# A change to a kernel

A Trainium2 kernel in Tile for eight cores. Each change is traced through the code before it is run; then its result is given, and at the end why.

## The inputs

From the reference program:

~~~python
D_MODEL = 1024
BATCH = 1
SEQ = 1024
DEPTH = 1
D_MIX = D_MODEL
CONV_CH = D_MIX // 2
CONV_GROUPS = 8
N_HEADS = 8
HEAD_DIM = 64
ATT_CH = N_HEADS * HEAD_DIM
CONV_WIDTH = 31
GRID_W = 64
MAX_KH = 8
KW = 16
EPS = 1e-6
PROJ_OUT = 3 * CONV_CH + 4 * ATT_CH
kernel_name = "hybrid_conformer_conv_natten_block"
_first_inputs = setup_float32
_narrow_inputs = setup_float32
_drawn_inputs = setup_float32
def setup_float32(seed: int = 0) -> dict:
    key = jax.random.key(0)
    ks = jax.random.split(key, 16)
    f32 = jnp.float32
    nrm = lambda k, s: jax.random.normal(k, s, f32)
    return {
        "x": nrm(ks[0], (BATCH, SEQ, D_MODEL)),
        "ln_g": 1.0 + 0.01 * nrm(ks[1], (DEPTH, D_MODEL)),
        "w_in": nrm(ks[2], (DEPTH, D_MODEL, PROJ_OUT)) * D_MODEL ** -0.5,
        "b_in": 0.01 * nrm(ks[3], (DEPTH, PROJ_OUT)),
        "dw_w": nrm(ks[4], (DEPTH, CONV_WIDTH, CONV_CH)) * CONV_WIDTH ** -0.5,
        "dw_b": 0.01 * nrm(ks[5], (DEPTH, CONV_CH)),
        "cln_g": 1.0 + 0.01 * nrm(ks[6], (DEPTH, CONV_CH)),
        "cln_b": 0.01 * nrm(ks[7], (DEPTH, CONV_CH)),
        "pw_w": nrm(ks[8], (DEPTH, CONV_CH, CONV_CH)) * CONV_CH ** -0.5,
        "pw_b": 0.01 * nrm(ks[9], (DEPTH, CONV_CH)),
        "rpb": 0.02 * nrm(ks[10], (DEPTH, N_HEADS, 2 * MAX_KH - 1, 2 * KW - 1)),
        "gn_conv_g": 1.0 + 0.01 * nrm(ks[11], (DEPTH, CONV_CH)),
        "gn_att_g": 1.0 + 0.01 * nrm(ks[12], (DEPTH, ATT_CH)),
        "w_out": nrm(ks[13], (DEPTH, D_MIX, D_MODEL)) * D_MIX ** -0.5,
        "final_g": 1.0 + 0.01 * nrm(ks[14], (D_MODEL,)),
    }
def setup_float32(seed=0):
    import zlib
    import numpy as np
    out = dict(_first_inputs(seed))
    spreads = {}
    factors = {'ln_g': 5.827,
     'dw_b': 29.293,
     'cln_g': 62.635,
     'cln_b': 64.0,
     'pw_b': 45.797,
     'rpb': 8.0,
     'gn_conv_g': 62.548,
     'gn_att_g': 64.0,
     'final_g': 33.043,
     'b_in': 6.355}
    for name, (base, spread) in spreads.items():
        noise = np.random.default_rng([zlib.crc32(name.encode()), seed]).standard_normal(out[name].shape)
        drawn = base * np.exp(spread * noise) if base else spread * noise
        out[name] = __import__('jax').numpy.asarray(drawn.astype(out[name].dtype))
    for name, factor in factors.items():
        out[name] = (out[name] * factor).astype(out[name].dtype)
    return out
def setup_float32(seed=0):
    out = dict(_narrow_inputs(seed))
    wider = {'cln_g': 8.97,
     'cln_b': 9.09,
     'pw_b': 8.93,
     'gn_conv_g': 8.89,
     'gn_att_g': 9.11,
     'final_g': 6.47}
    for name, times in wider.items():
        mean = out[name].mean()
        out[name] = (mean + times * (out[name] - mean)).astype(out[name].dtype)
    return out
def setup_float32(seed=0):
    import zlib
    import numpy as np
    out = dict(_drawn_inputs(seed))
    spreads = {}
    factors = {}
    for name, (base, spread) in spreads.items():
        noise = np.random.default_rng([zlib.crc32(name.encode()), seed]).standard_normal(out[name].shape)
        drawn = base * np.exp(spread * noise) if base else spread * noise
        out[name] = __import__('jax').numpy.asarray(drawn.astype(out[name].dtype))
    for name, factor in factors.items():
        out[name] = (out[name] * factor).astype(out[name].dtype)
    return out
def setup_inputs():
    return {k: jnp.asarray(v).astype(jnp.bfloat16) for k, v in setup_float32(0).items()}
~~~

## The kernel

This version passes the check below. Lines that stand in the diff are not repeated here, as marked.

~~~python
from concourse import mybir, bass
from concourse.replica_groups import logical_to_physical_core_id, get_dma_mask_from_physical
AF = mybir.ActivationFunctionType
ALU = mybir.AluOpType
BF = mybir.dt.bfloat16
F32 = mybir.dt.float32
EPS = 1e-6
EIGHT = ("core_a", "core_b", "hbm")
MASK = 30000.0
def input_shard_spec():
    return {
        "x": (None, EIGHT, None),
        "dw_w": (None, None, EIGHT),
        "dw_b": (None, EIGHT),
        "gn_att_g": (None, EIGHT),
        "gn_conv_g": (None, EIGHT),
        "rpb": (None, EIGHT, None, None),
    }
def kernel(tc, ins, outs):
    nc = tc.nc
    out = outs[0]
    with tc.sbuf_pool(name="sbuf", bufs=1) as sb, tc.psum_pool(name="ps", bufs=8) as pp:
        _body(tc, nc, ins, out, sb, pp)
def _body(tc, nc, ins, out, sb, pp):
    V, S, G, T = nc.vector, nc.scalar, nc.gpsimd, nc.tensor
    cnt = [0]
    def psf():
        cnt[0] += 1
        return pp.tile([128, 512], F32, name=f"ps{cnt[0]}", tag="ps")
    def psb():
        cnt[0] += 1
        return pp.tile([128, 1024], BF, name=f"ps{cnt[0]}", tag="ps")
    def st(shape, dt, name):
        return sb.tile(shape, dt, name=name)
    def ts(out, in0, s1, s2, op0, op1=None, eng=V):
        if op1 is None:
            eng.tensor_scalar(out=out, in0=in0, scalar1=s1, scalar2=None, op0=op0)
        else:
            eng.tensor_scalar(out=out, in0=in0, scalar1=s1, scalar2=s2, op0=op0, op1=op1)
    def tt(out, in0, in1, op, eng=V):
        eng.tensor_tensor(out=out, in0=in0, in1=in1, op=op)
    hn = [st([128, 2, 8, 128], BF, f"hn{i}") for i in range(4)]
    hm = [st([128, 2, 128], BF, f"hm{i}") for i in range(4)]
    uR = st([128, 4, 128], BF, "uR")
    zR = st([128, 4, 128], BF, "zR")
    yA = [st([128, 4, 64], BF, f"yA{w}") for w in range(2)]
# ... lines 47 to 94 stand in the diff
        ones512 = st([128, 128], BF, "ones512")
        V.memset(ones512[:], 1.0 / 512)
        rm = st([128, 12], BF, "rm")
        V.memset(rm[:], MASK)
        for p in range(4):
# ... lines 100 to 105 stand in the diff
        ssb = st([128, 1], F32, "ssb")
        ss = st([128, 1], F32, "ss")
        rstd = st([128, 1], F32, "rstd")
        S.activation(junk[:], xs[:, 512:1024], AF.Square, accum_out=ssa[:])
        V.tensor_tensor_reduce(out=junk2[:], in0=xs[:, 0:512], in1=xs[:, 0:512], scale=1.0, scalar=0.0, op0=ALU.mult, op1=ALU.add, accum_out=ssb[:])
# ... lines 111 to 156 stand in the diff
        pps = psb()
# ... lines 158 to 178 stand in the diff
        V.tensor_copy(dt_[:], di[:])
        cm = [st([128, 48], BF, f"cm{w}") for w in range(2)]
        for w in range(2):
            o1 = (ALU.is_lt, -8.5) if w == 0 else (ALU.is_gt, 7.5)
            o2 = (ALU.is_gt, 7.5) if w == 0 else (ALU.is_lt, -8.5)
            esl = slice(24, 48) if w == 0 else slice(0, 24)
            tmp = st([128, 24], BF, f"cmt{w}")
            ts(cm[w][:], dt_[:], o1[1], MASK, o1[0], ALU.mult)
            ts(tmp[:], dt_[:, esl], o2[1], MASK, o2[0], ALU.mult)
            tt(cm[w][:, esl], cm[w][:, esl], tmp[:], ALU.add)
        NK = [384, 512, 512, 384]
        OFF = [0, 384, 896, 1408]
        D0 = [4, 0, 0, 0]
        DN = [8, 12, 12, 8]
# ... lines 193 to 199 stand in the diff
        V.tensor_copy(pair[:, 0:64], id2[:])
        V.tensor_copy(pair[:, 64:128], id2[:])
        bd = st([128, 8, 16], BF, "bd")
# ... lines 203 to 216 stand in the diff
            be = 40 if w == 0 else 0
            for j in range(4):
                src = gr if j in (1, 2) else gt
                n = DN[j]
                d = slice(D0[j], D0[j] + n)
                nA = n * 32
                tt(tb[w][:, OFF[j]:OFF[j] + nA].rearrange("p (r c) -> p r c", c=32), src[:, d, 8:40],
                   cm[w][:, 8:40].unsqueeze(1).to_broadcast([128, n, 32]), ALU.add)
# ... lines 225 to 320 stand in the diff
            S.activation(rr[:], lr[:], AF.Exp, scale=-0.5)
            oz = st([64, 512], BF, f"oz{w}")
            tt(oz[:].rearrange("p (r c) -> p r c", c=32), a[0:64, :].rearrange("p (r c) -> p r c", c=32),
               zs[0:64, :].rearrange("p (r c) -> p r c", c=64)[:, :, 32 * w:32 * w + 32], ALU.mult)
            yT = st([64, 512], BF, f"yT{w}")
            tt(yT[:], oz[:], rr[:], ALU.mult)
# ... lines 327 to 379 stand in the diff
            ct[name] = st([128, 4, 128], dt, name)
            return ct[name]
        def bc4(ap):
            return ap.unsqueeze(1).to_broadcast([128, 4, 128])
        def ct1():
            mu = psf()
            for j in range(4):
                T.matmul(mu[:, 0:128], ones512[:], uR[:, j, :], start=(j == 0), stop=(j == 3))
            tt(t4("cent")[:], uR[:], bc4(mu[:, 0:128]), ALU.subtract)
            tt(t4("cent2")[:], ct["cent"][:], ct["cent"][:], ALU.mult)
        def ct2():
            vr = psf()
            for j in range(4):
# ... lines 393 to 422 stand in the diff
            lg = st([128, 128], F32, "lg")
            S.activation(lg[:], gs[:, 0:128], AF.Ln, bias=eps[:])
            rg = st([128, 128], BF, "rg")
            S.activation(rg[:], lg[:], AF.Exp, scale=-0.5)
            rgv = rg[:].rearrange("p (r w c) -> p w r c", r=2, w=2)
            for w in range(2):
# ... lines 429 to 446 stand in the diff
            fp = psf()
            T.matmul(fp[:, 0:1], pair[:], fs[:], start=True, stop=True)
            fr = st([128, 1], F32, f"fr{w}")
# ... lines 450 to 507 stand in the diff
~~~

## The check

Each version is built for the chip and then run in the instruction-level simulator with its race detector on. The run must end, and the outputs must be finite and agree with the reference within bounds. A version can fail by a data race, a semaphore race, a deadlock, NaN or inf, wrong values, a read of memory that it has not written, or a refusal by the build. The simulator fills memory that was never written with NaN and refuses most reads of bytes that still belong to an earlier tile. Tile gives a tile its slot at its first write; tiles of one tag take their slots in the order in which the code first writes them, while other ready work may be reordered; a deadlock over slots is found when the kernel is built.

## Change 1, to the kernel above

~~~diff
--- before.py
+++ after.py
@@ -47,48 +47,51 @@
     ev = [st([128, 8, 512], BF, f"ev{w}") for w in range(2)]
     mine = [st([128, 512], BF, f"mine{w}") for w in range(2)]
     with tc.manual_schedule(), tc.collective(replica_groups=[list(range(8))],
-                                             shared_outs=[t[:] for t in hn + [uR, zR] + yA + ev], sems=10) as cc:
+                                             shared_outs=[t[:] for t in hn + [uR, zR] + yA + ev], sems=12) as cc:
         xs = st([128, 1024], BF, "xs")
         nc.sync.dma_start(out=xs[:, 0:512], in_=ins["x"][0, :, 0:512])
         nc.scalar.dma_start(out=xs[:, 512:1024], in_=ins["x"][0, :, 512:1024])
+        S.preload_act_table_set("natural_log_exp_and_others")
         rp = st([15, 31], BF, "rp")
-        NROW = 44
+        NROW = 48
         prow = st([NROW, 128], BF, "prow")
         lrow = st([8, 128], BF, "lrow")
         V.memset(prow[:], 0.0)
-        nc.scalar.dma_start(out=lrow[:], in_=ins["ln_g"][0].rearrange("(k p) -> k p", p=128))
-        nc.scalar.dma_start(out=rp[:], in_=ins["rpb"][0, 0])
-        nc.scalar.dma_start(out=prow[11:42, 0:64], in_=ins["dw_w"][0])
-        S.preload_act_table_set("natural_log_exp_and_others")
+        nc.sync.dma_start(out=rp[:], in_=ins["rpb"][0, 0])
+        nc.sync.dma_start(out=lrow[:], in_=ins["ln_g"][0].rearrange("(k p) -> k p", p=128))
         pid = nc.sync.partition_id()
         csl = bass.ds(pid * 64, 64)
         wv = ins["w_in"][0].rearrange("(k p) (b c) -> p k b c", p=128, b=7)
         wqkv = st([128, 8, 192], BF, "wqkv")
         wab = st([128, 8, 128], BF, "wab")
         wz = st([128, 8, 128], BF, "wz")
-        for b in range(3):
-            nc.sync.dma_start(out=wqkv[:, :, 64 * b:64 * b + 64], in_=wv[:, :, 3 + b, csl])
-        nc.sync.dma_start(out=prow[0:7, 0:64], in_=ins["b_in"][0].rearrange("(b c) -> b c", b=7)[:, csl])
-        for b in range(2):
-            nc.sync.dma_start(out=wab[:, :, 64 * b:64 * b + 64], in_=wv[:, :, b, csl])
-        for i, nm in enumerate(("dw_b", "gn_att_g", "gn_conv_g")):
-            nc.sync.dma_start(out=prow[7 + i:8 + i, 0:64], in_=ins[nm][0:1])
+        pid2 = nc.scalar.partition_id()
+        csl2 = bass.ds(pid2 * 64, 64)
+        E = nc.dram_tensor("rpb_pad", [16, 80], BF)
+        rpp = st([16, 80], BF, "rpp")
+        V.memset(rpp[:], MASK)
+        nc.sync.dma_start(out=wab[:, :, 64:128], in_=wv[:, :, 1, csl])
+        warm = st([128, 512], BF, "warm")
+        V.memset(warm[:], 0.0)
+        def heat(n):
+            wp = psf()
+            for _ in range(n):
+                T.matmul(wp[:], warm[:, 0:128], warm[:], start=True, stop=True)
+        heat(7)
         ident = st([128, 128], BF, "ident")
         G.memset(ident[:], 1.0)
         G.affine_select(out=ident[:], in_=ident[:], pattern=[[-1, 128]], compare_op=ALU.is_equal, fill=0.0, base=0, channel_multiplier=1)
         flip = st([128, 4, 32], BF, "flip")
         G.memset(flip[:], 1.0)
-        G.affine_select(out=flip[:], in_=flip[:], pattern=[[-32, 4], [1, 32]], compare_op=ALU.is_equal, fill=0.0, base=-31, channel_multiplier=1)
+        G.affine_select(out=flip[:], in_=flip[:], pattern=[[32, 4], [1, 32]], compare_op=ALU.is_equal, fill=0.0, base=-127, channel_multiplier=1)
         di = st([128, 48], mybir.dt.int32, "di")
         for p in range(4):
             G.iota(di[32 * p:32 * p + 32, :], pattern=[[1, 48]], base=-8, channel_multiplier=-1)
         eps = st([128, 1], F32, "eps")
         V.memset(eps[:], EPS)
-        rpp = st([15, 80], BF, "rpp")
-        V.memset(rpp[:], MASK)
         u2 = st([128, 528], BF, "u2")
         V.memset(u2[:, 0:8], 0.0)
-        V.memset(u2[:, 519:528], 0.0)
+        V.memset(u2[:, 520:528], 0.0)
         m2 = st([128, 128], BF, "m2")
         V.memset(m2[0:64, :], 1.0 / 64)
         V.memset(m2[64:128, :], EPS / 64)
@@ -100,6 +103,14 @@
             V.memset(rm[32 * p:32 * p + 32, p:p + 8], 0.0)
         vp = st([128, 10, 128], BF, "vp")
         V.memset(vp[:, :, 64:128], 1.0)
+        ts(rpp[0:15, 24:55], rp[:], -1.0, None, ALU.mult)
+        nc.sync.dma_start(out=E[:, :], in_=rpp[:])
+        nc.sync.dma_start(out=wab[:, :, 0:64], in_=wv[:, :, 0, csl])
+        nc.sync.dma_start(out=prow[0:7, 0:64], in_=ins["b_in"][0].rearrange("(b c) -> b c", b=7)[:, csl])
+        nc.sync.dma_start(out=prow[12:43, 0:64], in_=ins["dw_w"][0])
+        nc.sync.dma_start(out=wqkv[:, :, 128:192], in_=wv[:, :, 5, csl])
+        for i, nm in enumerate(("dw_b", "gn_att_g", "gn_conv_g")):
+            nc.sync.dma_start(out=prow[7 + i:8 + i, 0:64], in_=ins[nm][0:1])
         junk = st([128, 512], F32, "junk")
         junk2 = st([128, 512], BF, "junk2")
         ssa = st([128, 1], F32, "ssa")
@@ -111,46 +122,51 @@
         lps = psb()
         T.transpose(lps[:, 0:8], lrow[:], ident[0:8, 0:8])
         lng = st([128, 8], F32, "lng")
-        V.tensor_copy(lng[:], lps[:, 0:8])
         tt(ss[:], ssa[:], ssb[:], ALU.add)
         S.activation(rstd[:], ss[:], AF.Ln, bias=eps[:], scale=1.0 / 1024)
         S.activation(rstd[:], rstd[:], AF.Exp, scale=-0.5)
+        gf0 = st([128, 960], BF, "gf0")
+        nc.scalar.dma_start(out=gf0[:], in_=bass.AP(E[:, :].tensor, 0, [[80, 4], [1, 32], [1, 960]]))
         dhi = st([128, 128], BF, "dhi")
         dlo = st([128, 128], BF, "dlo")
         ts(dhi[:], ident[:], rstd[:], None, ALU.mult)
         V.scalar_tensor_tensor(out=dlo[:], in0=ident[:], scalar=rstd[:], in1=dhi[:], op0=ALU.mult, op1=ALU.subtract)
+        V.tensor_copy(lng[:], lps[:, 0:8])
         for half in range(2):
             ps = psf()
             for kk in range(4):
                 k = half * 4 + kk
                 for n_, d_ in enumerate((dhi, dlo)):
                     T.matmul(ps[:, 128 * kk:128 * kk + 128], xs[:, 128 * k:128 * k + 128], d_[:], start=(n_ == 0), stop=(n_ == 1))
+            if half == 1:
+                heat(4)
             for i in range(2):
                 pi = half * 2 + i
                 tt(hm[pi][:], ps[:, 256 * i:256 * i + 256].rearrange("p (k t) -> p k t", k=2),
                    lng[:, 2 * pi:2 * pi + 2].unsqueeze(2).to_broadcast([128, 2, 128]), ALU.mult)
                 inc = cc.remote_dma_broadcast_einops(hn[pi][:], hm[pi][:], remote_sem=cc.sems[pi], repeat="R p k t -> S p k R t")
                 cc.wait_inc(cc.sems[pi], inc, acquire=[hn[pi][:]])
-        nc.sync.dma_start(out=wz[:, :, 0:64], in_=wv[:, :, 6, csl])
-        nc.sync.dma_start(out=wz[:, :, 64:128], in_=wv[:, :, 2, csl])
-        E = nc.dram_tensor("rpb_pad", [15, 80], BF)
-        ts(rpp[:, 24:55], rp[:], -1.0, None, ALU.mult)
-        nc.sync.dma_start(out=E[:, :], in_=rpp[:])
-        gf0 = st([128, 12, 48], BF, "gf0")
-        for p in range(4):
-            src = bass.AP(E[:, :].tensor, (3 - p) * 80, [[1, 32], [80, 12], [1, 48]])
-            nc.sync.dma_start(out=gf0[32 * p:32 * p + 32], in_=src)
+        gate = st([1, 2], BF, "gate")
+        S.copy(gate[:], hm[3][0:1, 0, 0:2])
+        for b in range(2):
+            nc.scalar.dma_start(out=wqkv[:, :, 64 * b:64 * b + 64], in_=wv[:, :, 3 + b, csl2])
+        nc.scalar.dma_start(out=wz[:, :, 0:64], in_=wv[:, :, 6, csl2])
+        nc.scalar.dma_start(out=wz[:, :, 64:128], in_=wv[:, :, 2, csl2])
         pw = st([128, 4, 512], BF, "pw")
-        nc.sync.dma_start(out=pw[:], in_=ins["pw_w"][0].rearrange("(p j) n -> p j n", j=4))
+        nc.scalar.dma_start(out=pw[:], in_=ins["pw_w"][0].rearrange("(p j) n -> p j n", j=4))
         cgb = st([128, 12], BF, "cgb")
-        for i, nm in enumerate(("cln_g", "cln_b", "pw_b")):
-            nc.sync.dma_start(out=cgb[:, 4 * i:4 * i + 4], in_=ins[nm][0].rearrange("(p j) -> p j", j=4))
+        for i, nm in enumerate(("cln_g", "cln_b")):
+            nc.scalar.dma_start(out=cgb[:, 4 * i:4 * i + 4], in_=ins[nm][0].rearrange("(p j) -> p j", j=4))
+        pbr = st([1, 512], BF, "pbr")
+        nc.scalar.dma_start(out=pbr[:], in_=ins["pw_b"][0:1])
+        ones1 = st([1, 128], BF, "ones1")
+        G.memset(ones1[:], 1.0)
         wo = [st([128, 4, 1024], BF, f"wo{i}") for i in range(2)]
         for i in range(2):
-            nc.sync.dma_start(out=wo[i][:], in_=ins["w_out"][0, 512 * i:512 * i + 512].rearrange("(p j) n -> p j n", j=4))
+            nc.scalar.dma_start(out=wo[i][:], in_=ins["w_out"][0, 512 * i:512 * i + 512].rearrange("(p j) n -> p j n", j=4))
         gf = st([128, 512], BF, "gf")
         for h in range(2):
-            nc.sync.dma_start(out=gf[64 * h:64 * h + 64, :], in_=ins["final_g"][512 * h:512 * h + 512].partition_broadcast(64))
+            nc.scalar.dma_start(out=gf[64 * h:64 * h + 64, :], in_=ins["final_g"][512 * h:512 * h + 512].partition_broadcast(64))
         id2 = st([128, 64], BF, "id2")
         tt(id2[:], ident[:, 0:64], ident[:, 64:128], ALU.add)
         V.tensor_copy(prow[:, 64:128], prow[:, 0:64])
@@ -158,21 +174,20 @@
         T.transpose(pps[:, 0:NROW], prow[:], ident[0:NROW, 0:NROW])
         pc = st([128, NROW], F32, "pc")
         V.tensor_copy(pc[:], pps[:, 0:NROW])
-        wq = st([128, 16, 2], BF, "wq")
+        wq = st([128, 17, 2], BF, "wq")
         for s in range(2):
             sl = slice(64 * s, 64 * s + 64)
-            src = pc[sl, 10 + s:42 + s].rearrange("p (m o) -> p m o", o=2)
             for o in range(2):
-                V.tensor_copy(wq[sl, :, o], src[:, :, 1 - o])
-        cw = st([128, 32, 64], BF, "cw")
-        tt(cw[:], id2[:].unsqueeze(1).to_broadcast([128, 32, 64]),
-           wq[:].rearrange("p m o -> p (m o)").unsqueeze(2).to_broadcast([128, 32, 64]), ALU.mult, eng=G)
+                c0 = 12 - o - s
+                ts(wq[sl, :, o], pc[sl, c0:c0 + 34].rearrange("p (m o) -> p m o", o=2)[:, :, 0], 0.5, None, ALU.mult)
+        cw = st([128, 34, 64], BF, "cw")
+        tt(cw[:], id2[:].unsqueeze(1).to_broadcast([128, 34, 64]),
+           wq[:].rearrange("p m o -> p (m o)").unsqueeze(2).to_broadcast([128, 34, 64]), ALU.mult, eng=G)
         bz = st([128, 3], F32, "bz")
         for (o, col, gcol) in ((0, 6, 8), (64, 2, 9)):
             sl = slice(o, o + 64)
             V.tensor_copy(bz[sl, 0:1], pc[sl, col:col + 1])
-            ts(bz[sl, 1:2], pc[sl, gcol:gcol + 1], 0.5, None, ALU.mult)
-            ts(bz[sl, 2:3], pc[sl, col:col + 1], 0.5, None, ALU.mult)
+            V.tensor_copy(bz[sl, 1:2], pc[sl, gcol:gcol + 1])
         hbb = st([128, 1], F32, "hbb")
         ts(hbb[:], pc[:, 1:2], 0.5, None, ALU.mult)
         dt_ = st([128, 48], F32, "dt_")
@@ -193,7 +208,10 @@
         BP = [0, 0, 4, 8]
         tb = [st([128, 1792], BF, f"tb{w}") for w in range(2)]
         for w in range(2):
-            V.memset(tb[w][:], MASK)
+            for j in range(4):
+                b0 = OFF[j] + DN[j] * 32
+                lo, hi = (0, BP[j]) if BP[j] else (DN[j], 16)
+                V.memset(tb[w][:, b0 + 8 * lo:b0 + 8 * hi], MASK)
         idp = st([128, 128], BF, "idp")
         V.tensor_copy(idp[:].rearrange("p (w r c) -> p r w c", w=2, c=32), ident[:].rearrange("p (r w c) -> p r w c", w=2, c=32))
         pair = st([128, 128], F32, "pair")
@@ -203,14 +221,12 @@
         V.memset(bd[:], 1.0 / 64)
         G.affine_select(out=bd[:], in_=bd[:], pattern=[[-16, 8], [0, 16]], compare_op=ALU.is_ge, fill=0.0, base=0, channel_multiplier=1)
         G.affine_select(out=bd[:], in_=bd[:], pattern=[[16, 8], [0, 16]], compare_op=ALU.is_ge, fill=0.0, base=15, channel_multiplier=-1)
-        for w in range(2):
-            V.memset(ev[w][:], 0.0)
         gt = st([128, 12, 48], BF, "gt")
         gr = st([128, 12, 48], BF, "gr")
         def table_flip():
             for i in range(2):
                 gps = psf()
-                T.matmul(gps[:, 0:288], flip[:].rearrange("p a b -> p (a b)"), gf0[:, 6 * i:6 * i + 6].rearrange("p d e -> p (d e)"), start=True, stop=True)
+                T.matmul(gps[:, 0:288], flip[:].rearrange("p a b -> p (a b)"), gf0[:].rearrange("p (d e) -> p d e", e=80)[:, 6 * i:6 * i + 6, 0:48], start=True, stop=True)
                 S.copy(gt[:, 6 * i:6 * i + 6].rearrange("p d e -> p (d e)"), gps[:, 0:288])
             tt(gr[:], gt[:], rm[:].unsqueeze(2).to_broadcast([128, 12, 48]), ALU.add)
         def table(w):
@@ -225,96 +241,131 @@
                 bo = OFF[j] + nA + 8 * BP[j]
                 tt(tb[w][:, bo:bo + 8 * n].rearrange("p (r c) -> p r c", c=8), src[:, d, be:be + 8],
                    cm[w][:, be:be + 8].unsqueeze(1).to_broadcast([128, n, 8]), ALU.add)
-        pqk = [psf(), psf()]
+        table_flip()
+        heat(4)
+        table(0)
+        table(1)
         pv = psf()
         pab = [psf(), psf()]
         pwp = st([128, 4, 4, 128], BF, "pwp")
+        H = [slice(0, 512), slice(512, 1024)]
         def hk(k):
             return hn[k // 2][:, k % 2].rearrange("p r t -> p (r t)")
-        def proj(p, wt, k, n=512):
+        for k in range(8):
+            ho = hk(k).rearrange("p (n o) -> p o n", o=2)
+            for b in (1, 0):
+                for s_ in range(2):
+                    T.matmul(pab[b][64 * s_:64 * s_ + 64, :], wab[:, k, 64 * b:64 * b + 64], ho[:, 1 - s_], start=(k == 0), stop=(k == 7))
             for hf in range(2):
-                o = p[hf][:] if isinstance(p, list) else p[64 * hf:64 * hf + 64, :]
-                T.matmul(o, wt[:, k, :] if n == 128 else wt, hk(k)[:, 512 * hf:512 * hf + 512], start=(k == 0), stop=(k == 7))
-        for i in range(4):
-            ks = (2 * i, 2 * i + 1)
-            if i == 2:
-                table_flip()
-            for k in ks:
-                proj(pqk, wqkv[:, k, 0:128], k)
-            for k in ks:
-                proj(pv, wqkv[:, k, 128:192], k)
-            for k in ks:
-                proj(pab, wab[:, k, :], k)
-        table(0)
-        table(1)
+                T.matmul(pv[64 * hf:64 * hf + 64, :], wqkv[:, k, 128:192], hk(k)[:, H[hf]], start=(k == 0), stop=(k == 7))
+        th = st([128, 512], BF, "th")
+        S.preload_act_table_set("exp_and_others")
+        S.activation(th[:], pab[1][:], AF.Tanh, bias=hbb[:], scale=0.5)
+        S.preload_act_table_set("natural_log_exp_and_others")
+        ts(th[:], th[:], 1.0, None, ALU.add)
+        V.scalar_tensor_tensor(out=u2[:, 8:520], in0=pab[0][:], scalar=pc[:, 0:1], in1=th[:], op0=ALU.add, op1=ALU.mult)
         qT = st([64, 1024], BF, "qT")
         kT = st([64, 1024], BF, "kT")
         vs = st([128, 512], BF, "vs")
-        th = st([64, 1024], BF, "th")
-        ah = st([64, 1024], BF, "ah")
-        H = [slice(0, 512), slice(512, 1024)]
-        for hf in range(2):
+        vb = st([128, 2, 8, 8], BF, "vb")
+        def qk(hf):
+            p = psf()
+            for k in range(8):
+                T.matmul(p[:], wqkv[:, k, 0:128], hk(k)[:, H[hf]], start=(k == 0), stop=(k == 7))
+            return p
+        def qk_evac(hf, p):
+            S.activation(kT[:, H[hf]], p[64:128, :], AF.Identity, bias=pc[64:128, 4:5])
             ts(qT[:].rearrange("p (w r c) -> p r w c", w=2, c=32)[:, 8 * hf:8 * hf + 8],
-               pqk[hf][0:64, :].rearrange("p (r w c) -> p r w c", w=2, c=32), pc[0:64, 3:4], -0.125, ALU.add, ALU.mult)
-            S.activation(kT[:, H[hf]], pqk[hf][64:128, :], AF.Identity, bias=pc[64:128, 4:5])
-        ts(vs[:].rearrange("p (w r c) -> p r w c", w=2, c=32), pv[:].rearrange("p (r w c) -> p r w c", w=2, c=32),
-           pc[:, 5:6], None, ALU.add)
-        vb = st([128, 2, 8, 8], BF, "vb")
-        vsv = vs[:].rearrange("p (w r c) -> p w r c", w=2, c=32)
-        V.tensor_copy(vb[:, 0], vsv[:, 1, :, 0:8])
-        V.tensor_copy(vb[:, 1], vsv[:, 0, :, 24:32])
-        S.preload_act_table_set("exp_and_others")
-        for hf in range(2):
-            S.activation(th[:, H[hf]], pab[hf][64:128, :], AF.Tanh, bias=hbb[64:128, :], scale=0.5)
-            ts(ah[:, H[hf]], pab[hf][0:64, :], pc[0:64, 0:1], 0.5, ALU.add, ALU.mult)
-        ts(th[:], th[:], 1.0, None, ALU.add)
-        thv = th[:].rearrange("p (n o) -> p n o", o=2)
-        ahv = ah[:].rearrange("p (n o) -> p n o", o=2)
-        tt(u2[0:64, 8:520], thv[:, :, 1], ahv[:, :, 1], ALU.mult)
-        tt(u2[64:128, 7:519], thv[:, :, 0], ahv[:, :, 0], ALU.mult)
+               p[0:64, :].rearrange("p (r w c) -> p r w c", w=2, c=32), pc[0:64, 3:4], -0.125, ALU.add, ALU.mult)
+        def v_evac():
+            ts(vs[:].rearrange("p (w r c) -> p r w c", w=2, c=32), pv[:].rearrange("p (r w c) -> p r w c", w=2, c=32),
+               pc[:, 5:6], None, ALU.add)
+            vsv = vs[:].rearrange("p (w r c) -> p w r c", w=2, c=32)
+            V.tensor_copy(vb[:, 0], vsv[:, 1, :, 0:8])
+            V.tensor_copy(vb[:, 1], vsv[:, 0, :, 24:32])
+        pvt = [None]
+        def v_transpose():
+            pvt[0] = psb()
+            for w in range(2):
+                for rb in range(2):
+                    i = 2 * w + rb
+                    T.transpose(pvt[0][:, 128 * i:128 * i + 128], vs[:, 256 * w + 128 * rb:256 * w + 128 * rb + 128], ident[:])
+            for w in range(2):
+                for hf in range(2):
+                    T.transpose(pvt[0][64 * hf:64 * hf + 64, 512 + 64 * w:576 + 64 * w], vb[64 * hf:64 * hf + 64, w].rearrange("p r c -> p (r c)"),
+                                ident[64 * hf:64 * hf + 64, 64 * hf:64 * hf + 64])
+        def vp_evac():
+            for w in range(2):
+                S.copy(vp[:, 5 * w:5 * w + 4, 0:64].rearrange("p (h r) c -> p r h c", h=2),
+                       pvt[0][:, 256 * w:256 * w + 256].rearrange("p (r h c) -> p r h c", r=2, h=2))
+            V.tensor_copy(vp[:].rearrange("p (w k) c -> p w k c", w=2)[:, :, 4, 0:64], pvt[0][:, 512:640].rearrange("p (w c) -> p w c", w=2))
         kv = kT[:].rearrange("p (r c) -> p r c", c=64)
         A0 = [0, 0, 1, 2]
         NA = [2, 3, 3, 2]
         pj = {}
+        pts = {}
         av = {}
-        def scores(w, j):
+        sp = {}
+        def s_mm(w, j):
             bc = 32 if w == 0 else 24
-            n, off, na, a0 = NK[j], OFF[j], NA[j], A0[j]
-            s_ps = psf()
+            n, na, a0 = NK[j], NA[j], A0[j]
+            s_ps = sp[w, j] = psf()
             lq = qT[:, 512 * w + 128 * j:512 * w + 128 * j + 128]
+            nr = 12 if j == 0 else 16
             T.matmul(s_ps[:, 0:128 * na], lq, kv[:, 4 * a0:4 * (a0 + na), 32 * w:32 * w + 32], start=True, stop=True)
-            T.matmul(s_ps[:, 128 * na:n], lq, kv[:, :, bc:bc + 8], start=True, stop=True)
+            if j == 0:
+                T.matmul(s_ps[:, 256:320], lq, kv[:, 0:8, bc:bc + 8], start=True, stop=True)
+            else:
+                T.matmul(s_ps[:, 128 * na:n], lq, kv[:, :, bc:bc + 8], start=True, stop=True)
+        def smax(w, j):
+            n, off = NK[j], OFF[j]
+            m = 320 if j == 0 else n
             sbj = st([128, n], F32, f"s{w}{j}")
             mx = st([128, 1], F32, f"mx{w}{j}")
-            V.tensor_tensor_reduce(out=sbj[:], in0=s_ps[:, 0:n], in1=tb[w][:, off:off + n], scale=1.0, scalar=3.0e38,
+            V.tensor_tensor_reduce(out=sbj[:, 0:m], in0=sp[w, j][:, 0:m], in1=tb[w][:, off:off + m], scale=1.0, scalar=3.0e38,
                                    op0=ALU.add, op1=ALU.min, accum_out=mx[:])
             p_ = st([128, n], BF, f"p{w}{j}")
-            S.activation(p_[:], sbj[:], AF.Exp, bias=mx[:], scale=-1.0)
+            S.activation(p_[:, 0:m], sbj[:, 0:m], AF.Exp, bias=mx[:], scale=-1.0)
             pj[w, j] = p_
+        def scores(w, j):
+            s_mm(w, j)
+            smax(w, j)
         def pv_(w, j):
             n, na, a0 = NK[j], NA[j], A0[j]
+            ptp = psb()
+            for c in range(na):
+                T.transpose(ptp[:, 128 * c:128 * c + 128], pj[w, j][:, 128 * c:128 * c + 128], ident[:])
+            m = 64 if j == 0 else 128
+            T.transpose(ptp[0:m, 128 * na:n], pj[w, j][:, 128 * na:128 * na + m], ident[:])
+            pts[w, j] = ptp
+        def pt_evac(w, j, eng):
+            n, na = NK[j], NA[j]
+            ptp = pts[w, j]
+            pt = pts[w, j] = st([128, n], BF, f"pt{w}{j}")
+            cp = V.tensor_copy if eng is V else S.copy
             if j == 0:
+                cp(pt[:, 0:256], ptp[:, 0:256])
+                cp(pt[0:64, 256:384], ptp[0:64, 256:384])
+            else:
+                cp(pt[:], ptp[:, 0:n])
+        def av_(w, j):
+            na, a0 = NA[j], A0[j]
+            if w not in av:
                 av[w] = psf()
-            ptp = psb()
-            for c in range(na + 1):
-                T.transpose(ptp[:, 128 * c:128 * c + 128], pj[w, j][:, 128 * c:128 * c + 128], ident[:])
-            pt = st([128, n], BF, f"pt{w}{j}")
-            if j % 2 == 0:
-                V.tensor_copy(pt[:], ptp[:, 0:n])
-            else:
-                S.copy(pt[:], ptp[:, 0:n])
-            return pt
-        def av_(w, j, pt):
-            na, a0 = NA[j], A0[j]
+            pt = pts[w, j]
             for c in range(na + 1):
                 ch = 5 * w + (a0 + c if c < na else 4)
-                T.matmul(av[w][:, 128 * j:128 * j + 128], vp[:, ch, :], pt[:, 128 * c:128 * c + 128], start=(c == 0), stop=(c == na))
-        def att_norm(w):
+                kk = slice(0, 64) if (j == 0 and c == na) else slice(0, 128)
+                T.matmul(av[w][:, 128 * j:128 * j + 128], vp[kk, ch, :], pt[kk, 128 * c:128 * c + 128], start=(c == 0), stop=(c == na))
+        an = {}
+        def an1(w):
             a = av[w]
             sq = st([128, 512], BF, f"sq{w}")
             S.activation(sq[:], a[:], AF.Square)
-            ms = psf()
+            ms = an[w] = psf()
             T.matmul(ms[:], m2[:], sq[:], start=True, stop=True)
+        def an2(w):
+            ms, a = an[w], av[w]
             lr = st([64, 512], F32, f"lr{w}")
             S.activation(lr[:], ms[0:64, :], AF.Ln)
             rr = st([64, 512], BF, f"rr{w}")
@@ -327,53 +378,48 @@
             inc = cc.remote_dma_broadcast_einops(yA[w][:], yT[:].rearrange("p (s f) -> p s f", s=8), remote_sem=cc.sems[6 + w],
                                                  rearrange="R (p j) S f -> S (R p) j f", sizes={"j": 4})
             cc.wait_inc(cc.sems[6 + w], inc, acquire=[yA[w][:]])
-        zg = st([128, 1024], BF, "zg")
+        zc = st([128, 1024], BF, "zc")
+        ze = st([128, 1024], F32, "ze")
         zt = st([128, 1024], BF, "zt")
         zs = st([128, 1024], BF, "zs")
-        def zproj(hf):
-            pz = psf()
-            for k in range(8):
-                T.matmul(pz[:], wz[:, k, :], hk(k)[:, H[hf]], start=(k == 0), stop=(k == 7))
-            S.activation(zt[:, H[hf]], pz[:], AF.Tanh, bias=bz[:, 2:3], scale=0.5)
-            ts(zg[:, H[hf]], pz[:], bz[:, 0:1], bz[:, 1:2], ALU.add, ALU.mult)
-        zproj(0)
-        zproj(1)
-        S.preload_act_table_set("natural_log_exp_and_others")
-        scores(0, 0)
-        pvt = psb()
-        for w in range(2):
-            for rb in range(2):
-                i = 2 * w + rb
-                T.transpose(pvt[:, 128 * i:128 * i + 128], vs[:, 256 * w + 128 * rb:256 * w + 128 * rb + 128], ident[:])
-        for w in range(2):
-            for hf in range(2):
-                T.transpose(pvt[64 * hf:64 * hf + 64, 512 + 64 * w:576 + 64 * w], vb[64 * hf:64 * hf + 64, w].rearrange("p r c -> p (r c)"),
-                            ident[64 * hf:64 * hf + 64, 64 * hf:64 * hf + 64])
-        scores(0, 1)
-        for w in range(2):
-            S.copy(vp[:, 5 * w:5 * w + 4, 0:64].rearrange("p (h r) c -> p r h c", h=2),
-                   pvt[:, 256 * w:256 * w + 256].rearrange("p (r h c) -> p r h c", r=2, h=2))
-            V.tensor_copy(vp[:, 5 * w + 4, 0:64], pvt[:, 512 + 64 * w:576 + 64 * w])
-        ts(zt[:], zt[:], 1.0, None, ALU.add)
-        tt(zs[:], zt[:], zg[:], ALU.mult)
-        inc = cc.remote_dma_broadcast_einops(zR[:], zs[64:128, :].rearrange("p (s f) -> p s f", s=8), remote_sem=cc.sems[4],
-                                             rearrange="R (p j) S f -> S (R p) j f", sizes={"j": 4})
-        cc.wait_inc(cc.sems[4], inc, acquire=[zR[:]])
-        for j in range(4):
-            G.tensor_copy(pwp[:, j], pw[:, j].rearrange("p (q o) -> p o q", o=4))
-        cgf = st([128, 12], F32, "cgf")
-        G.tensor_copy(cgf[:], cgb[:])
-        pcv = psf()
-        for m in range(16):
-            T.matmul(pcv[:], cw[:, 2 * m:2 * m + 2, :].rearrange("p o c -> p (o c)"), u2[:, m:m + 512], start=(m == 0), stop=(m == 15))
-        scores(0, 2)
+        zp = {}
+        def z_mm(hf, lo=0, hi=8):
+            if lo == 0:
+                zp[hf] = psf()
+            for k in range(lo, hi):
+                T.matmul(zp[hf][:], wz[:, k, :], hk(k)[:, H[hf]], start=(k == 0), stop=(k == 7))
+        def z1(hf):
+            ts(zc[:, H[hf]], zp[hf][:], bz[:, 0:1], -40.0, ALU.add, ALU.max)
+            S.activation(ze[:, H[hf]], zc[:, H[hf]], AF.Exp, scale=-1.0)
+            S.activation(ze[:, H[hf]], ze[:, H[hf]], AF.Ln, bias=1.0)
+            S.activation(zt[:, H[hf]], ze[:, H[hf]], AF.Exp, scale=-1.0)
+        def z2(hf):
+            V.scalar_tensor_tensor(out=zs[:, H[hf]], in0=zc[:, H[hf]], scalar=bz[:, 1:2], in1=zt[:, H[hf]], op0=ALU.mult, op1=ALU.mult)
+        def z_send():
+            inc = cc.remote_dma_broadcast_einops(zR[:], zs[64:128, :].rearrange("p (s f) -> p s f", s=8), remote_sem=cc.sems[4],
+                                                 rearrange="R (p j) S f -> S (R p) j f", sizes={"j": 4})
+            cc.wait_inc(cc.sems[4], inc, acquire=[zR[:]])
+        gx = st([128, 4, 128], BF, "gx")
+        bx = st([128, 4, 128], BF, "bx")
+        def pool_prep():
+            for j in range(4):
+                G.tensor_copy(pwp[:, j], pw[:, j].rearrange("p (q o) -> p o q", o=4))
+            G.tensor_copy(gx[:], cgb[:, 0:4].unsqueeze(2).to_broadcast([128, 4, 128]))
+            G.tensor_copy(bx[:], cgb[:, 4:8].unsqueeze(2).to_broadcast([128, 4, 128]))
+        cvp = []
+        def conv(lo, hi):
+            if lo == 0:
+                cvp.append(psf())
+            for m in range(lo, hi):
+                T.matmul(cvp[0][:], cw[:, 2 * m:2 * m + 2, :].rearrange("p o c -> p (o c)"), u2[:, m:m + 512], start=(m == 0), stop=(m == 16))
         uT = st([64, 1024], BF, "uT")
-        uTv = uT[:].rearrange("p (n o) -> p n o", o=2)
-        S.activation(uTv[:, :, 0], pcv[0:64, :], AF.Identity, bias=pc[0:64, 7:8])
-        ts(uTv[:, :, 1], pcv[64:128, :], pc[64:128, 7:8], None, ALU.add)
-        inc = cc.remote_dma_broadcast_einops(uR[:], uT[:].rearrange("p (s f) -> p s f", s=8), remote_sem=cc.sems[5],
-                                             rearrange="R (p j) S f -> S (R p) j f", sizes={"j": 4})
-        cc.wait_inc(cc.sems[5], inc, acquire=[uR[:]])
+        def u_send():
+            uTv = uT[:].rearrange("p (n o) -> p n o", o=2)
+            S.activation(uTv[:, :, 0], cvp[0][0:64, :], AF.Identity, bias=pc[0:64, 7:8])
+            ts(uTv[:, :, 1], cvp[0][64:128, :], pc[64:128, 7:8], None, ALU.add)
+            inc = cc.remote_dma_broadcast_einops(uR[:], uT[:].rearrange("p (s f) -> p s f", s=8), remote_sem=cc.sems[5],
+                                                 rearrange="R (p j) S f -> S (R p) j f", sizes={"j": 4})
+            cc.wait_inc(cc.sems[5], inc, acquire=[uR[:]])
         yc = st([128, 4, 2, 64], BF, "ycT")
         ct = {}
         def t4(name, dt=BF):
@@ -393,30 +439,28 @@
                 T.matmul(vr[:, 0:128], ones512[:], ct["cent2"][:, j, :], start=(j == 0), stop=(j == 3))
             lv = st([128, 128], F32, "lv")
             S.activation(lv[:], vr[:, 0:128], AF.Ln, bias=eps[:])
-            rv = st([128, 128], BF, "rv")
+            rv = ct["rv"] = st([128, 128], BF, "rv")
             S.activation(rv[:], lv[:], AF.Exp, scale=-0.5)
-            tt(t4("cn")[:], ct["cent"][:], bc4(rv[:]), ALU.mult)
-            v_ = t4("v_")
-            for j in range(4):
-                ts(v_[:, j], ct["cn"][:, j], cgf[:, j:j + 1], cgf[:, 4 + j:5 + j], ALU.mult, ALU.add)
-            ts(t4("vc")[:], v_[:], -40.0, None, ALU.max)
-        def ct3():
+        def ct2b():
+            tt(t4("cn")[:], ct["cent"][:], bc4(ct["rv"][:]), ALU.mult)
+            tt(t4("vg")[:], ct["cn"][:], gx[:], ALU.mult)
+            tt(t4("v_")[:], ct["vg"][:], bx[:], ALU.add)
+            ts(t4("vc")[:], ct["v_"][:], -40.0, None, ALU.max)
             e_ = t4("e_", F32)
             S.activation(e_[:], ct["vc"][:], AF.Exp, scale=-1.0)
             S.activation(e_[:], e_[:], AF.Ln, bias=1.0)
             S.activation(t4("sg")[:], e_[:], AF.Exp, scale=-1.0)
+        def ct3():
             tt(t4("ac")[:], ct["v_"][:], ct["sg"][:], ALU.mult)
+            pws = ct["pws"] = psf()
+            for jo in range(4):
+                T.matmul(pws[:, 128 * jo:128 * jo + 128], pbr[0:1, :].rearrange("q (p j) -> q j p", j=4)[:, jo], ones1[:], start=True, stop=False)
+                for j in range(4):
+                    T.matmul(pws[:, 128 * jo:128 * jo + 128], pwp[:, j, jo, :], ct["ac"][:, j, :], start=False, stop=(j == 3))
         def ct4():
-            pws = psf()
-            for jo in range(4):
-                for j in range(4):
-                    T.matmul(pws[:, 128 * jo:128 * jo + 128], pwp[:, j, jo, :], ct["ac"][:, j, :], start=(j == 0), stop=(j == 3))
-            yb = t4("yb")
-            for jo in range(4):
-                ts(yb[:, jo], pws[:, 128 * jo:128 * jo + 128], cgf[:, 8 + jo:9 + jo], None, ALU.add)
-            tt(t4("y2")[:], yb[:], yb[:], ALU.mult)
-            tt(t4("yz")[:], yb[:], zR[:], ALU.mult)
-        def ct5():
+            pv4 = ct["pws"][:].rearrange("p (j t) -> p j t", j=4)
+            S.activation(t4("y2")[:], pv4, AF.Square)
+            tt(t4("yz")[:], pv4, zR[:], ALU.mult)
             gs = psf()
             for j in range(4):
                 T.matmul(gs[:, 0:128], bd[:].rearrange("p a b -> p (a b)"), ct["y2"][:, j, :], start=(j == 0), stop=(j == 3))
@@ -429,18 +473,22 @@
                 tt(yc[:, :, w].rearrange("p j (r c) -> p j r c", r=2), ct["yz"][:].rearrange("p j (r w c) -> p w j r c", r=2, w=2)[:, w],
                    rgv[:, w].unsqueeze(1).to_broadcast([128, 4, 2, 32]), ALU.mult)
         op = {}
-        def out_conv(w):
+        def out_x(w):
             o = op[w] = psf()
             for h in range(2):
                 T.matmul(o[64 * h:64 * h + 64, :], idp[:, 64 * w:64 * w + 64], xs[:, 512 * h:512 * h + 512], start=True, stop=False)
+        def out_conv(w, stop=False):
+            o = op[w]
             for j in range(4):
                 for h in range(2):
-                    T.matmul(o[64 * h:64 * h + 64, :], yc[:, j, w, :], wo[0][:, j, 512 * h:512 * h + 512], start=False, stop=False)
-        def out_att(w):
+                    T.matmul(o[64 * h:64 * h + 64, :], yc[:, j, w, :], wo[0][:, j, 512 * h:512 * h + 512], start=False, stop=stop and j == 3)
+        def out_att(w, stop=False):
             o = op[w]
             for j in range(4):
                 for h in range(2):
-                    T.matmul(o[64 * h:64 * h + 64, :], yA[w][:, j, :], wo[1][:, j, 512 * h:512 * h + 512], start=False, stop=(j == 3))
+                    T.matmul(o[64 * h:64 * h + 64, :], yA[w][:, j, :], wo[1][:, j, 512 * h:512 * h + 512], start=False, stop=stop and j == 3)
+        def final(w):
+            o = op[w]
             fs = st([128, 1], F32, f"fs{w}")
             fj = st([128, 512], BF, f"fj{w}")
             S.activation(fj[:], o[:], AF.Square, accum_out=fs[:])
@@ -450,58 +498,107 @@
             S.activation(fr[:], fp[:, 0:1], AF.Ln, bias=eps[:], scale=1.0 / 1024)
             S.activation(fr[:], fr[:], AF.Exp, scale=-0.5)
             V.scalar_tensor_tensor(out=mine[w][:], in0=o[:], scalar=fr[:], in1=gf[:], op0=ALU.mult, op1=ALU.mult)
-            recv = cc.sems[8 + w]
-            for arm in tc.SwitchCoreId([mybir.EngineType.Pool], n=128):
+        def gather(w):
+            ov = out[0].rearrange("(R r w c) (h n) -> w h r c R n", R=8, r=2, w=2, h=2)
+            for arm in tc.SwitchCoreId([mybir.EngineType.Pool, mybir.EngineType.SP], n=128):
                 r = arm.logical % 8
                 root = arm.logical - r
                 pa = logical_to_physical_core_id(root)
-                if r != 0:
-                    cc.remote_dma(ev[w][:, r], mine[w][:], remote_sem=recv, pid=pa % 8, routing_id=arm.pa.rid,
-                                  dma_engine_mask=get_dma_mask_from_physical(logical_to_physical_core_id(arm.logical), pa))
-                else:
-                    cc.wait_inc(recv, 3 * 16 + 4 * 8, acquire=[ev[w][:]])
-        def store(w):
-            ov = out[0].rearrange("(R r w c) (h n) -> w h r c R n", R=8, r=2, w=2, h=2)
-            for own in (True, False):
                 for h in range(2):
-                    for r in range(2):
-                        ps_ = slice(64 * h + 32 * r, 64 * h + 32 * r + 32)
-                        eng = nc.sync if (r == 0 or w == 0) else nc.scalar
-                        if own:
-                            eng.dma_start(out=ov[w, h, r][:, 0, :], in_=mine[w][ps_, :])
-                        else:
-                            eng.dma_start(out=ov[w, h, r][:, 1:8, :], in_=ev[w][ps_, 1:8, :])
-        scores(0, 3)
-        p00 = pv_(0, 0)
-        scores(1, 0)
-        p01 = pv_(0, 1)
-        av_(0, 0, p00)
-        scores(1, 1)
-        p02 = pv_(0, 2)
-        av_(0, 1, p01)
+                    recv = cc.sems[8 + 2 * w + h]
+                    hp = slice(64 * h, 64 * h + 64)
+                    if r != 0:
+                        cc.remote_dma(ev[w][hp, r], mine[w][hp, :], remote_sem=recv, pid=pa % 8, routing_id=arm.pa.rid,
+                                      dma_engine_mask=get_dma_mask_from_physical(logical_to_physical_core_id(arm.logical), pa))
+                    else:
+                        cc.wait_inc(recv, 3 * 16 + 4 * 8, acquire=[ev[w][hp]])
+                if r == 0:
+                    for own in (True, False):
+                        for h in range(2):
+                            for rr in range(2):
+                                ps_ = slice(64 * h + 32 * rr, 64 * h + 32 * rr + 32)
+                                if own:
+                                    nc.sync.dma_start(out=ov[w, h, rr][:, 0, :], in_=mine[w][ps_, :])
+                                else:
+                                    nc.sync.dma_start(out=ov[w, h, rr][:, 1:8, :], in_=ev[w][ps_, 1:8, :])
+        pq0 = qk(0)
+        v_evac()
+        qk_evac(0, pq0)
+        v_transpose()
+        conv(0, 8)
+        vp_evac()
+        s_mm(0, 0)
+        smax(0, 0)
+        conv(8, 13)
+        s_mm(1, 0)
+        smax(1, 0)
+        conv(13, 17)
+        pv_(0, 0)
+        pool_prep()
+        pq1 = qk(1)
+        u_send()
+        pt_evac(0, 0, S)
+        qk_evac(1, pq1)
+        av_(0, 0)
+        pv_(1, 0)
+        pt_evac(1, 0, S)
+        z_mm(0, 0, 3)
         ct1()
-        scores(1, 2)
-        p03 = pv_(0, 3)
-        av_(0, 2, p02)
+        s_mm(0, 1)
+        av_(1, 0)
+        smax(0, 1)
+        z_mm(0, 3, 5)
         ct2()
-        scores(1, 3)
-        p10 = pv_(1, 0)
-        av_(0, 3, p03)
-        att_norm(0)
-        p11 = pv_(1, 1)
-        av_(1, 0, p10)
+        s_mm(0, 2)
+        z_mm(0, 5, 8)
+        smax(0, 2)
+        ct2b()
+        s_mm(0, 3)
+        pv_(0, 1)
+        z1(0)
+        smax(0, 3)
+        pt_evac(0, 1, V)
+        z_mm(1, 0, 4)
+        pv_(0, 2)
+        av_(0, 1)
+        pt_evac(0, 2, V)
         ct3()
-        p12 = pv_(1, 2)
-        av_(1, 1, p11)
+        z_mm(1, 4, 8)
+        pv_(0, 3)
+        av_(0, 2)
         ct4()
-        p13 = pv_(1, 3)
-        av_(1, 2, p12)
-        av_(1, 3, p13)
-        att_norm(1)
-        ct5()
+        z2(0)
+        z1(1)
+        pt_evac(0, 3, V)
+        av_(0, 3)
+        s_mm(1, 1)
+        smax(1, 1)
+        an1(0)
+        z2(1)
+        z_send()
+        s_mm(1, 2)
+        smax(1, 2)
+        an2(0)
+        s_mm(1, 3)
+        pv_(1, 1)
+        smax(1, 3)
+        pt_evac(1, 1, S)
+        av_(1, 1)
+        out_x(0)
         out_conv(0)
+        out_att(0, True)
+        pv_(1, 2)
+        final(0)
+        gather(0)
+        pt_evac(1, 2, V)
+        av_(1, 2)
+        pv_(1, 3)
+        pt_evac(1, 3, S)
+        av_(1, 3)
+        an1(1)
+        an2(1)
+        out_x(1)
         out_conv(1)
-        out_att(0)
-        store(0)
-        out_att(1)
-        store(1)
+        out_att(1, True)
+        final(1)
+        gather(1)
~~~

### Trace

1. Hunks in order.
 - Semaphores go from 10 to 12; the loads are reordered between the sync and scalar queues; NROW becomes 48 and `dw_w` moves to `prow[12:43]`; `rpp` and `E` become [16, 80]; `heat` is added on PSUM tag "ps"; the `flip` pattern changes; the `u2` tail zero moves to 520.
 - `rpp` is filled and stored to `E` early; `gf0` becomes one overlapping-row DMA [128, 960].
 - Weights are loaded on the scalar queue; `pbr`, `ones1` are new; `wq` and `cw` grow to 17 and 34 taps; `bz` loses a column.
 - `tb` memsets become partial; the `ev` memset goes.
 - Projections are regrouped (`pab` per branch, tokens split by parity); q/k and v become functions; scores and pv are split; j = 0 is cut to 320 columns.
 - z gating changes to exp/ln; `z_send`, `u_send`, `pool_prep`, `conv` become functions.
 - `ct2b`, `ct3`, `ct4` are rearranged; `final` and `gather` replace the old tail; a new call sequence follows.

2. Does the new `gf0` read stay in `E`? Offset 80p + i + f has its maximum at 240 + 31 + 959 = 1230, below 16·80 = 1280. Row 15 comes from `V.memset(rpp[:], MASK)`, so all 1280 elements are written. The last row is needed for exactly this reach.

3. Does `flip` match? The new condition is partition = 127 − 32a − b = 32(3−a) + 31 − b, which holds offset 80(3−a) + 31 − b. The old partition 32a + 31 − b held (3−a)·80 + 31 − b. Output row (a, b) receives the same values, and `d e -> e=80`, `0:48` selects the old columns.

4. Are the conv taps right? Both parities now land at `u2[:, 8:520]`, rows 0-63 odd tokens (s=0), rows 64-127 even. The tap for window m is 2m − o − s. `c0 = 12 - o - s` with step 2 reads row 12 + 2m − o − s, so m=0, o=s=1 reads row 10 (zero), m=8 with o=s=0 reads tap 16, and m=16 reads row 44, zero. The slice end is at most 46 of 48. `u2[:, 16:528]` at m=16 ends at the width, and 520:528 is zeroed. The factor 0.5 replaces the halving in `ah`. This agrees.

5. Does j = 0 read unwritten columns? Scores fill 0:256 and 256:320; `p_` is written 0:320; `pv_` transposes 256:320 into 64 rows; `pt[0:64, 256:384]` and `vp[0:64, ...]` are what `av_` contracts. Each read is covered. The partial `tb` memsets cover rows 8-16, 12-16, 0-4, 0-8 for j = 0 to 3, and `table` fills the rest.

6. Can PSUM slots run out? Around `pv_(0, 3)` and `ct4` the live tiles are `av[0]`, `av[1]`, `zp[1]`, `pws`, one `ptp` and `gs`, six of eight. Earlier, `pab` twice, `pv` and `pq0` make four. Near `s_mm(1, 3)` the live set is `av[0]`, `av[1]`, `ms`, scores and one `ptp`, and each score tile is released by `smax`. No cycle.

7. Does the bias matmul break accumulation in `pws`? For each jo, start=True on `pbr` clears the bits of the whole bank in the written quadrants, as the PSUM page of the Trainium skill states, but groups jo run one after another and data of finished groups stays. `(p j) -> j p` gives pw_b[4p + jo], the old `cgb` value. `ones1` comes from a Pool memset. Closed.

8. Are the gather counts consistent? Indices 8 + 2w + h reach 11 of 12. Each half has its own semaphore, expected 3·16 + 4·8 = 80, as earlier for the whole tile. The store, which now stands under `if r == 0`, reads `ev[w][ps_, 1:8, :]`, filled on that core by seven senders, so dropping the memset leaves only index 0 there, which no store reads.

9. Who fills the shared receive buffers before they are read? Three matter: `uR`, `zR`, `yA`.
 - `uR`: `u_send()` is called after `conv(13, 17)`, and `ct1()` follows with `mu` reading `uR[:, j, :]`. The wait `cc.wait_inc(cc.sems[5], inc, acquire=[uR[:]])` stands ahead of the read.
 - `yA[0]`: the `cc.wait_inc(cc.sems[6 + w], ...)` in `an2(0)` precedes `out_att(0, True)`; for w=1 `an2(1)` precedes `out_att(1, True)`.
 - `zR`: its only writer is `z_send`, with `cc.remote_dma_broadcast_einops(zR[:], zs[64:128, :]...)` and `cc.wait_inc(cc.sems[4], inc, acquire=[zR[:]])`. Its reader is in `ct4`: `tt(t4("yz")[:], pv4, zR[:], ALU.mult)`.

10. Which of these comes first? The call list reads `ct3()`, `z_mm(1, 4, 8)`, `pv_(0, 3)`, `av_(0, 2)`, `ct4()`, `z2(0)`, `z1(1)`, `pt_evac(0, 3, V)`, `av_(0, 3)`, `s_mm(1, 1)`, `smax(1, 1)`, `an1(0)`, `z2(1)`, `z_send()`. So `ct4` is issued before even `z2(0)` has produced the first half of `zs`. Before the change the send and wait for `zR` stood ahead of the first `ct1()`, and `yz` was formed much later.

11. Could anything else write `zR` first? The declaration `zR = st([128, 4, 128], BF, "zR")` has no memset in the printed lines, and `shared_outs` only names it as a receive target. Dependencies follow the order of the code, so the read cannot depend on a later write; it would at most make the later write wait. On Vector the `yz` instruction also stands ahead of `z2(0)` and `z2(1)` in a strict FIFO, so a core's own send cannot precede its read. All eight cores run the same list, each sending only after its own `ct4`.

12. What shows? The first core to reach `ct4` reads `zR` with no peer having sent, hence bytes nobody wrote, NaN in the simulator. A slower core could meet a peer's write unordered with its read, which is a race. If the read were not refused, any NaN would spread through `yz` into `yc` and the output.

13. Weighing: tap arithmetic, table flip, j = 0 cut, slots and gather counts hold. The `zR` read ahead of its only write is certain on every schedule for the earliest core; the race with peers and NaN in outputs come after it. The forecast is a read of unwritten memory.

Verdict before the run: it reads memory that it has not written, or goes out of bounds (chance of passing: 4 in 100).

### Result

The version read memory that it had not written, or went out of bounds.

~~~text
concourse.bass_interp.WorkerFailure: Worker process crashed during simulation: 1 (exit code 1), 2 (exit code 1), 3 (exit code 1), 4 (exit code 1), 5 (exit code 1), 6 (exit code 1), 7 (exit code 1), 8 (exit code 1)
Worker 1 raised RuntimeError: Attempt to read data for sbuf tensor zR_109 (id: 15) accessed memory that's uninitialized
(The other workers' errors are in this exception's `raised`, and on stderr.)
~~~

## Trying a fix

Steps 9 to 12 found it: worker 1's uninitialized sbuf tensor `zR_109` is `zR`, read by `ct4` before `z_send`. The repair must put the send and its `cc.sems[4]` wait ahead of that read. Moving the `ct4()` call before `out_x(0)` does so ahead of `yc`'s use.

~~~diff
--- before.py
+++ after.py
@@ -567,5 +567,4 @@
         pv_(0, 3)
         av_(0, 2)
-        ct4()
         z2(0)
         z1(1)
@@ -585,4 +584,5 @@
         pt_evac(1, 1, S)
         av_(1, 1)
+        ct4()
         out_x(0)
         out_conv(0)
~~~

The `yz` read now follows the receive into `zR` and waits for its count, while each core sends before it waits, so no cycle of cores arises. `pws` lives longer: at most five PSUM tiles are live at `pv_(0, 3)`, four at `pv_(1, 1)` and three in `ct4`, below eight. `yc` is still complete before `out_conv(0)`. The remaining risk is a fault hidden behind this one, in `gather` or in the values. Chance of passing: 85 in 100.

The patched version passed the check.

The run confirms that holding the `zR` read for the announced count cures the fault; the patched version was not run on a chip. Moving all of `ct4()` moves more than the fault needs: `y2` and the `gs` matmuls do not use `zR`, yet they too give up their earlier place, and `pws` is held longer. `ct4()` straight after `z_send()` would close the fault by the same rule. By last use in issue order only two PSUM tiles are live in the moved `ct4()`, `av[1]` and `pws` or `gs`, so the three named above is only an upper bound; five are also live at `s_mm(1, 2)`: `av[0]`, `av[1]`, `pws`, `ms` and the scores.

## Why change 1 failed

By the eight-core tools' rule, `cc.wait_inc` as called here executes nothing itself and holds later accesses of the buffers in `acquire=`; a read traced before it gets no wait. Before the change, the send and its `cc.wait_inc` stood ahead of `ct1()`, hence of `ct4()`.

The result on a chip would be harmed too: `yz` would be formed from whatever bytes stood in `zR`, and nothing would order the peers' writes into `zR` with the read.

The trace in hindsight. The forecast was right, by the right cause. Step 10 decided it by reading the call list; step 11 closed the other writers and the cores' own sends.

Step 6 counts too many tiles, though its conclusion holds. By last use in issue order, `pws` is last read by `yz`, before `gs` is first written, so at `ct4` in the failing version five tiles are live, not six: `av[0]`, `av[1]`, `zp[1]`, the `ptp` of `pv_(0, 3)`, and `pws` or `gs`. Likewise `av[0]` and `ms` are last read in `an2(0)`, before `s_mm(1, 3)`, so they are not live there. Both `pab` tiles are last read before `pq0` is written. Five of eight are also live at `pv_(0, 1)`: `av[0]`, `av[1]`, `zp[0]`, the scores of `s_mm(0, 3)` and one `ptp`. In step 1, "`bz` loses a column" is loose: the tile keeps its shape [128, 3], and only the write of its third column goes.

The failing version reached the simulator, so it had been built without a deadlock over slots, as step 6 concluded. The patched version's run bears out the flip, taps and gather counts of steps 3, 4 and 8 in the simulator. Step 12's race between cores was not shown by any run.

To carry over. When inline code with a remote push and its `cc.wait_inc` is turned into functions and the calls are reordered, check for each receive buffer that the call holding the wait comes before the call holding the first read, because the wait protects only accesses traced after it.
